# A change to a kernel

A Trainium2 kernel in Tile for eight cores. Each change is traced through the code before it is run; then its result is given, and at the end why.

## The inputs

From the reference program:

~~~python
D_MODEL = 2048
BATCH = 1
SEQ = 512
DEPTH = 1
CHUNK = 64
Q_BLOCK = 128
SB_HEADS = 8
SB_HEAD_DIM = 128
SB_WIDTH = SB_HEADS * SB_HEAD_DIM
SA_HEADS = 8
SA_HEAD_DIM = 128
SA_WIDTH = SA_HEADS * SA_HEAD_DIM
IDX_HEADS = 16
IDX_DIM = 64
TOPK_MAX = 256
RMS_EPS = 1e-6
IN_WIDTH = 4 * SB_WIDTH + 4 * SA_WIDTH + IDX_HEADS * IDX_DIM + IDX_DIM + IDX_HEADS + 2 * D_MODEL
kernel_name = "hybrid_stickbreak_dsa_gated_block"
_drawn_inputs = setup_float32
def setup_float32(seed: int = 0) -> dict:
    key = jax.random.key(0)
    ks = jax.random.split(key, 7)
    x = jax.random.normal(ks[0], (BATCH, SEQ, D_MODEL), jnp.float32)
    norm_gain = 1.0 + 0.01 * jax.random.normal(ks[1], (DEPTH, D_MODEL), jnp.float32)
    w_in = jax.random.normal(ks[2], (DEPTH, D_MODEL, IN_WIDTH), jnp.float32) * D_MODEL ** -0.5
    w_branch_sb = jax.random.normal(ks[3], (DEPTH, SB_WIDTH, D_MODEL), jnp.float32) * SB_WIDTH ** -0.5
    w_branch_sa = jax.random.normal(ks[4], (DEPTH, SA_WIDTH, D_MODEL), jnp.float32) * SA_WIDTH ** -0.5
    w_out = jax.random.normal(ks[5], (DEPTH, D_MODEL, D_MODEL), jnp.float32) * D_MODEL ** -0.5
    final_norm_gain = 1.0 + 0.01 * jax.random.normal(ks[6], (D_MODEL,), jnp.float32)
    return {"x": x, "norm_gain": norm_gain, "w_in": w_in, "w_branch_sb": w_branch_sb,
            "w_branch_sa": w_branch_sa, "w_out": w_out, "final_norm_gain": final_norm_gain}
def setup_float32(seed=0):
    import zlib
    import numpy as np
    out = dict(_drawn_inputs(seed))
    spreads = {}
    factors = {'norm_gain': 3.462, 'final_norm_gain': 5.574}
    for name, (base, spread) in spreads.items():
        noise = np.random.default_rng([zlib.crc32(name.encode()), seed]).standard_normal(out[name].shape)
        drawn = base * np.exp(spread * noise) if base else spread * noise
        out[name] = __import__('jax').numpy.asarray(drawn.astype(out[name].dtype))
    for name, factor in factors.items():
        out[name] = (out[name] * factor).astype(out[name].dtype)
    return out
def setup_inputs():
    return {k: jnp.asarray(v).astype(jnp.bfloat16) for k, v in setup_float32(0).items()}
~~~

## The kernel

This version passes the check below.

~~~python
import numpy as np
import concourse.bass as bass
from concourse import mybir
from concourse.libnrt import PhysicalAddress, get_dma_mask_from_physical
from concourse.masks import make_identity
from concourse.replica_groups import logical_to_physical_core_id
BF = mybir.dt.bfloat16
F32 = mybir.dt.float32
ACT = mybir.ActivationFunctionType
ALU = mybir.AluOpType
AX = mybir.AxisListType
GROUPS = [list(range(8))]
NEG = -1.0e30
GONE = -3.0e38
GONE_T = -2.0e38
def input_shard_spec():
    cols = ("core_a", "core_b", "hbm")
    return {
        "x": (None, cols, None),
        "w_branch_sb": (None, None, cols),
        "w_branch_sa": (None, None, cols),
        "w_out": (None, None, cols),
        "final_norm_gain": (cols,),
    }
def kernel(tc, ins, outs):
    nc = tc.nc
    x, w_in, out = ins["x"][0], ins["w_in"][0], outs[0][0]
    P, S, D, KT = 128, 512, 2048, 16
    wv_all = w_in.rearrange("(k p) c -> p k c", p=P)
    pid_s = nc.sync.partition_id()
    slopes = np.exp2(-(np.arange(8, dtype=np.float32) + 1.0))
    cst_np = np.zeros((8, P, 4), np.float32)
    cst_np[:, :, 0] = slopes[:, None]
    cst_np[:, :, 1] = (64.0 * (np.arange(8) + 1.0))[:, None]
    cst_d = nc.inline_tensor(cst_np, name="percore")
    with tc.sbuf_pool(name="const", bufs=1) as cp, tc.sbuf_pool(name="act", bufs=1) as ap, \
            tc.sbuf_pool(name="wts", bufs=4) as wp, tc.sbuf_pool(name="tmp", bufs=2) as tp, \
            tc.psum_pool(name="mm", bufs=3) as mmp, tc.psum_pool(name="tps", bufs=2) as tpp, \
            tc.psum_pool(name="at", bufs=2) as atp, tc.psum_pool(name="acc", bufs=1) as accp:
        G_SB, G_SA = 9296, 11344
        xown = tp.tile([64, D], BF, name="xown", bufs=1)
        nc.sync.dma_start(out=xown[:], in_=x[:, :])
        gnat = cp.tile([KT, P], BF, name="gnat")
        nc.sync.dma_start(out=gnat[:], in_=ins["norm_gain"][0].rearrange("(k p) -> k p", p=P))
        w_kw = cp.tile([P, KT, 80], BF, name="w_kw")
        nc.sync.dma_start(out=w_kw[:], in_=wv_all[:, :, 9216:9296])
        def load_w(col0, stride=P, after=None):
            t = wp.tile([P, KT, P], BF, tag="w", name="w_in")
            if after is not None:
                nc.gpsimd.tensor_copy(out=t[0:1, 0, 0:1], in_=after)
            nc.sync.dma_start(out=t[:], in_=wv_all[:, :, bass.ds(pid_s * stride + col0, P)])
            return t
        w_qi = wp.tile([P, KT, P], BF, tag="w", name="w_qi")
        def load_qi(k0, k1):
            nc.sync.dma_start(out=w_qi[:, k0:k1, :], in_=wv_all[:, k0:k1, bass.ds(pid_s * P + 8192, P)])
        cst = cp.tile([P, 16], F32, name="cst")
        nc.sync.dma_start(out=cst[:, 0:4], in_=cst_d[bass.ds(pid_s, 1), :, :].rearrange("o p f -> (o p) f"))
        load_qi(0, 4)
        ident = cp.tile([P, P], BF, name="ident")
        make_identity(nc, ident[:])
        ET = mybir.EngineType
        order = tc.manual_schedule(engines={ET.PE, ET.Activation, ET.DVE})
        order.__enter__()
        early = tc.manual_schedule(engines={ET.Pool, ET.SP})
        early.__enter__()
        warm = atp.tile([P, S], F32, tag="at", name="warm")
        def warmup(n):
            for _ in range(n):
                nc.tensor.matmul(warm[:, 0:P], lhsT=ident[:], rhs=ident[:], start=True, stop=True)
        warmup(10)
        xo = cp.tile([P, KT, 64], BF, name="xo")
        xops = [tpp.tile([P, 8, P], BF, tag="tps", name="xops") for _ in range(2)]
        def x_transposes(k0, k1):
            for k in range(k0, k1):
                nc.tensor.transpose(xops[k // 8][:, k % 8, 0:64], xown[:, k * P:(k + 1) * P], ident[0:64, 0:64])
        x_transposes(0, 8)
        nc.vector.tensor_copy(out=xo[:, 0:4, :], in_=xops[0][:, 0:4, 0:64])
        nc.scalar.copy(out=w_qi[0:1, 4, 0:1], in_=xops[0][0:1, 7, 0:1])
        load_qi(4, 8)
        gps = accp.tile([P, 8, P], BF, tag="acc", name="gps")
        nc.tensor.transpose(gps[:, 0, 0:KT], gnat[:], ident[0:KT, 0:KT])
        gT = cp.tile([P, KT], F32, name="gT")
        nc.vector.tensor_copy(out=gT[:], in_=gps[:, 0, 0:KT])
        x_transposes(8, 16)
        xgf = cp.tile([P, KT, 64], F32, tag="t_w_branch_sb", name="xgf")
        xg2 = cp.tile([P, 2, KT, 64], BF, name="xg2")
        for g in range(2):
            ks = slice(8 * g, 8 * g + 8)
            nc.vector.tensor_tensor(out=xgf[:, ks], in0=xops[g][:, :, 0:64],
                                    in1=gT[:, ks].unsqueeze(2).to_broadcast([P, 8, 64]), op=ALU.mult)
            nc.scalar.copy(out=xg2[:, 0, ks], in_=xgf[:, ks])
            if g == 0:
                nc.scalar.copy(out=xo[:, 4:8, :], in_=xops[0][:, 4:8, 0:64])
                nc.scalar.copy(out=w_qi[0:1, 8, 0:1], in_=xo[0:1, 4, 0:1])
                load_qi(8, 12)
        wq2 = cp.tile([P, 2, KT, P], BF, tag="big_e", name="wq2")
        def fold_wq(c):
            for j in range(5):
                if (c, j) == (1, 2):
                    nc.vector.tensor_copy(out=w_qi[0:1, 12, 0:1], in_=wq2[0:1, 1, 4, 0:1])
                    load_qi(12, 16)
                k = 4 * c + j
                if j < 4:
                    nc.vector.tensor_scalar(out=wq2[:, 0, k, :], in0=w_qi[:, k, :], scalar1=gT[:, k:k + 1],
                                            scalar2=None, op0=ALU.mult)
                if j > 0:
                    nc.vector.scalar_tensor_tensor(out=wq2[:, 1, k - 1, :], in0=w_qi[:, k - 1, :],
                                                   scalar=gT[:, k - 1:k], in1=wq2[:, 0, k - 1, :], op0=ALU.mult,
                                                   op1=ALU.subtract)
        fold_wq(0)
        nc.vector.tensor_copy(out=xo[:, 8:16, :], in_=xops[1][:, :, 0:64])
        xR = cp.tile([P, 4, 8, 4, 64], BF, tag="big_d", name="xR")
        xov = xo[:].rearrange("p (c k) f -> p c (k f)", c=4)
        with tc.collective(replica_groups=GROUPS, shared_outs=[xR[:]], sems=4, stream="x") as cc:
            def send_x(c):
                return cc.remote_dma_broadcast_einops(xR[:, c].rearrange("p r k f -> p r (k f)"), xov[:, c],
                                                      remote_sem=cc.sems[c], repeat="R p f -> S p R f")
            inc = [send_x(0), send_x(1)]
            identf = cp.tile([P, P], F32, name="identf")
            make_identity(nc, identf[:])
            onesf = cp.tile([P, P], F32, name="onesf")
            nc.gpsimd.memset(onesf[:], 1.0)
            epst = cp.tile([P, 16], F32, name="epst")
            nc.gpsimd.memset(epst[:], -0.5)
            dist = cp.tile([P, S], F32, name="dist")
            nc.gpsimd.iota(dist[:], pattern=[[-1, S]], base=384, channel_multiplier=1,
                           allow_small_or_imprecise_dtypes=True)
            kio = cp.tile([64, S], F32, name="kio")
            nc.gpsimd.iota(kio[:], pattern=[[1, S]], base=0, channel_multiplier=0, allow_small_or_imprecise_dtypes=True)
            nv = cp.tile([64, S], F32, name="nv")
            nc.gpsimd.tensor_scalar(out=nv[:], in0=kio[:], scalar1=cst[0:64, 1:2], scalar2=None, op0=ALU.is_ge)
            inc += [send_x(2), send_x(3)]
            nc.gpsimd.tensor_tensor(out=xg2[:, 1], in0=xgf[:], in1=xg2[:, 0], op=ALU.subtract)
            for c in range(4):
                cc.wait_inc(cc.sems[c], inc[c], acquire=[xR[:, c]])
        def xr(k):
            return xR[:, k // 4, :, k % 4, :]
        xT = cp.tile([P, KT, S], BF, tag="big_b", name="xT")
        def gain_x(k, eng):
            dst = xT[:, k, :].rearrange("p (r f) -> p r f", r=8)
            if eng == "v":
                nc.vector.tensor_scalar(out=dst, in0=xr(k), scalar1=gT[:, k:k + 1], scalar2=None, op0=ALU.mult)
            else:
                nc.scalar.activation(out=dst, in_=xr(k), func=ACT.Copy, scale=gT[:, k:k + 1])
        ssq_t = cp.tile([64, 16], F32, name="ssq")
        ssq = ssq_t[:, 0:1]
        sq = cp.tile([64, D], BF, tag="t_w_branch_sa", name="sq")
        nc.scalar.activation(out=sq[:], in_=xown[:], func=ACT.Square, accum_out=ssq)
        ms_t = cp.tile([64, 16], F32, name="ms")
        ms = ms_t[:, 0:1]
        rso_t = cp.tile([64, 16], F32, name="rso")
        rso = rso_t[:, 0:1]
        dg = cp.tile([64, 64], F32, name="dg")
        fold_wq(1)
        nc.vector.tensor_scalar(out=ms, in0=ssq, scalar1=1.0 / D, scalar2=1e-6, op0=ALU.mult, op1=ALU.add)
        nc.gpsimd.tensor_tensor(out=rso, in0=ms, in1=epst[0:64, 0:1], op=ALU.pow)
        kst = ap.tile([P, 8, 2, 64], BF, name="kst")
        nc.gpsimd.memset(kst[64:128, :, 1, :], 0.0)
        w_ksb = wp.tile([P, KT, P], BF, tag="w", name="w_in")
        nc.vector.tensor_copy(out=w_ksb[0:1, 0, 0:1], in_=wq2[0:1, 1, 7, 0:1])
        nc.sync.dma_start(out=w_ksb[:], in_=wv_all[:, :, bass.ds(pid_s * P + 1024, P)])
        fold_wq(2)
        nc.vector.tensor_scalar(out=dg[:], in0=identf[0:64, 0:64], scalar1=rso, scalar2=None, op0=ALU.mult)
        gain_x(2, "v")
        gain_x(3, "v")
        fold_wq(3)
        for c in range(4):
            gain_x(4 * c, "a")
            gain_x(4 * c + 1, "a")
        bias = cp.tile([P, S], F32, name="bias")
        nc.scalar.activation(out=bias[:], in_=dist[:], func=ACT.Abs, scale=cst[:, 0:1])
        esel = cp.tile([P, P], BF, name="esel")
        nc.gpsimd.tensor_scalar(out=esel[:], in0=ident[:], scalar1=NEG, scalar2=None, op0=ALU.mult)
        ipair = cp.tile([P, 64], F32, name="ipair")
        nc.gpsimd.tensor_tensor(out=ipair[:], in0=identf[:, 0:64], in1=identf[:, 64:128], op=ALU.add)
        mneg = cp.tile([64, S], F32, name="mneg")
        nc.gpsimd.tensor_scalar(out=mneg[:], in0=nv[:], scalar1=NEG, scalar2=None, op0=ALU.mult)
        warmup(15)
        pk = atp.tile([P, S], F32, tag="at", name="pk")
        def pk_half(l, k0=0, k1=KT):
            for k in range(k0, k1):
                nc.tensor.matmul(pk[0:80, 0:64], lhsT=w_kw[:, k, :], rhs=xg2[:, l, k, :],
                                 start=(l == 0 and k == 0), stop=(l == 1 and k == KT - 1))
        ps_qi = mmp.tile([P, S], F32, tag="mm", name="ps_qi")
        def qi_chunk(c):
            for k in range(4 * c, 4 * c + 4):
                for l in range(2):
                    nc.tensor.matmul(ps_qi[:], lhsT=wq2[:, l, k, :], rhs=xr(k), start=(k == 0 and l == 0),
                                     stop=(k == KT - 1 and l == 1))
        pk_half(0, 0, 8)
        qi_chunk(0)
        qi_chunk(1)
        pk_half(0, 8, KT)
        qi_chunk(2)
        pk_half(1)
        rown = cp.tile([P, 64], F32, name="rown")
        rps = atp.tile([P, S], F32, tag="at", name="rps")
        nc.tensor.matmul(rps[:, 0:64], lhsT=onesf[0:64, :], rhs=dg[:], start=True, stop=True)
        nc.vector.tensor_copy(out=rown[:], in_=rps[:, 0:64])
        kf = ap.tile([64, 64], F32, name="kf")
        nc.vector.tensor_tensor(out=kf[:], in0=pk[0:64, 0:64], in1=rown[0:64, :], op=ALU.mult)
        khl = ap.tile([64, 2, 64], BF, name="khl")
        nc.vector.tensor_copy(out=khl[:, 0, :], in_=kf[:])
        nc.vector.tensor_tensor(out=khl[:, 1, :], in0=kf[:], in1=khl[:, 0, :], op=ALU.subtract)
        wT = ap.tile([P, 2, 64], F32, name="wT")
        for d in range(2):
            nc.vector.tensor_copy(out=wT[64:80, d, :], in_=pk[64:80, 0:64])
        for k in (6, 7, 10, 11):
            gain_x(k, "v")
        qi_chunk(3)
        qhl = ap.tile([P, 2, S], BF, name="qhl")
        nc.scalar.copy(out=qhl[:, 0, :], in_=ps_qi[:])
        nc.vector.tensor_tensor(out=qhl[:, 1, :], in0=ps_qi[:], in1=qhl[:, 0, :], op=ALU.subtract)
        gain_x(14, "v")
        gain_x(15, "v")
        rbc4 = cp.tile([P, 8, 64], F32, name="rbc4")
        rbc = rbc4[:].rearrange("p r f -> p (r f)")
        qst = ap.tile([P, 8, 2, 64], BF, name="qst")
        xresT = cp.tile([P, 2, 8, 64], BF, name="xresT")
        with tc.collective(replica_groups=GROUPS, shared_outs=[qst[:], kst[:], rbc4[:], xresT[:]], sems=4,
                           stream="idx") as cc:
            i3 = cc.remote_dma_broadcast_einops(rbc4[:], rown[:], remote_sem=cc.sems[2], repeat="R p f -> S p R f")
            i1 = cc.remote_dma_broadcast_einops(kst[64:128, :, 0, :], khl[:, 0, :], remote_sem=cc.sems[0],
                                                repeat="R p f -> S p R f")
            i1 += cc.remote_dma_broadcast_einops(kst[0:64], khl[:], remote_sem=cc.sems[0],
                                                 repeat="R p l f -> S p R l f")
            i2 = 0
            for l in range(2):
                for h in range(2):
                    i2 += cc.remote_dma_broadcast_einops(
                        qst[l * 64:(l + 1) * 64, :, h, :],
                        qhl[h * 64:(h + 1) * 64, l, :].rearrange("p (s f) -> p s f", s=8),
                        remote_sem=cc.sems[1], rearrange="R p S f -> S p R f")
            cc.wait_inc(cc.sems[0], i1, acquire=[kst[:]])
            cc.wait_inc(cc.sems[1], i2, acquire=[qst[:]])
            cc.wait_inc(cc.sems[2], i3, acquire=[rbc4[:]])
            i4 = sum(cc.remote_dma_broadcast_einops(xresT[:, j], xo[:].rearrange("p (s j) f -> p j s f", s=8)[:, j],
                                                    remote_sem=cc.sems[3], rearrange="R p S f -> S p R f")
                     for j in range(2))
            cc.wait_inc(cc.sems[3], i4, acquire=[xresT[:]])
        early.__exit__(None, None, None)
        gate_mark = qhl[0:1, 1, 0:1]
        w_qsb = load_w(0, after=gate_mark)
        w_v = cp.tile([P, KT, 2, P], BF, tag="big_c", name="w_v")
        nc.gpsimd.tensor_copy(out=w_v[0:1, 0, 0, 0:1], in_=gate_mark)
        nc.sync.dma_start(out=w_v[:, :, 0, :], in_=wv_all[:, :, bass.ds(pid_s * P + 2048, P)])
        nc.gpsimd.tensor_copy(out=w_v[0:1, 0, 1, 0:1], in_=gate_mark)
        nc.sync.dma_start(out=w_v[:, :, 1, :], in_=wv_all[:, :, bass.ds(pid_s * P + 6144, P)])
        w_zsb = load_w(3072, after=gate_mark)
        w_ksa = load_w(5120, after=gate_mark)
        w_qsa = load_w(4096)
        w_zsa = load_w(7168)
        wg = [load_w((G_SB if i < 2 else G_SA) + (i % 2) * P, stride=256) for i in range(4)]
        clock = [0.0]
        deferred = []
        def defer(us, fn):
            deferred.append((clock[0] + us, len(deferred), fn))
        def run_deferred():
            while True:
                due = sorted([d for d in deferred if d[0] <= clock[0]])
                if not due:
                    return
                deferred.remove(due[0])
                due[0][2]()
        def scaled(ps, out_ap, scale=1.0):
            raw = tp.tile([P, S], F32, tag="raw", name="raw")
            nc.scalar.activation(out=raw[:], in_=ps[:], func=ACT.Copy, scale=scale)
            nc.gpsimd.tensor_tensor(out=out_ap, in0=raw[:], in1=rbc, op=ALU.mult)
        def proj(w, name, done):
            ps = mmp.tile([P, S], F32, tag="mm", name="ps_" + name)
            for k in range(KT):
                nc.tensor.matmul(ps[:], lhsT=w[:, k, :], rhs=xT[:, k, :], start=(k == 0), stop=(k == KT - 1))
                yield 0.262
            done(ps)
        HS = 128.0 ** -0.5
        res = {}
        def qk(w, name, scale):
            t = ap.tile([P, S], BF, name=name)
            res[name] = t
            return proj(w, name, lambda ps: scaled(ps, t[:], scale))
        def zproj(w, name):
            t = ap.tile([P, S], F32, name=name)
            res[name] = t
            def done(ps):
                zt = tp.tile([P, S], F32, tag="e0", name="zt")
                scaled(ps, zt[:])
                def act():
                    th = tp.tile([P, S], F32, tag="zth", name="zth")
                    nc.scalar.activation(out=th[:], in_=zt[:], func=ACT.Tanh, scale=0.5)
                    nc.gpsimd.tensor_tensor(out=th[:], in0=th[:], in1=zt[:], op=ALU.mult)
                    nc.gpsimd.tensor_tensor(out=t[:], in0=th[:], in1=zt[:], op=ALU.add)
                defer(2.0, act)
            return proj(w, name, done)
        gts = [ap.tile([P, 2, S], F32, name="gt%d" % b) for b in range(2)]
        def gate(i):
            t = gts[i // 2][:, i % 2, :]
            def done(ps):
                nc.vector.tensor_tensor(out=t, in0=ps[:], in1=rbc, op=ALU.mult)
                defer(1.5, lambda: nc.scalar.activation(out=t, in_=t, func=ACT.Tanh, scale=0.5))
            return proj(wg[i], "g%d" % i, done)
        v = ap.tile([P, 4, 2, P], BF, name="v")
        rstd = cp.tile([P, 16], F32, name="rstd")
        def vproj():
            for tp2 in range(2):
                ps = mmp.tile([P, 2, 256], F32, tag="mm", name="ps_v")
                for tt in range(2):
                    t = tp2 * 2 + tt
                    for k in range(KT):
                        nc.tensor.matmul(ps[:, tt, :], lhsT=xT[:, k, t * P:(t + 1) * P],
                                         rhs=w_v[:, k, :, :].rearrange("p a b -> p (a b)"),
                                         start=(k == 0), stop=(k == KT - 1))
                        yield 0.131
                for tt in range(2):
                    t = tp2 * 2 + tt
                    nc.scalar.activation(out=v[:, t, :, :].rearrange("p a b -> p (a b)"), in_=ps[:, tt, :],
                                         func=ACT.Copy, scale=rstd[:, t:t + 1])
        queue = [qk(w_ksb, "k_sb", 1.0), qk(w_qsb, "q_sb", HS), vproj(), zproj(w_zsb, "z_sb"),
                 qk(w_ksa, "k_sa", 1.0), qk(w_qsa, "q_sa", HS), zproj(w_zsa, "z_sa"),
                 gate(0), gate(1), gate(2), gate(3)]
        queue_left = [len(queue)]
        def fill(us):
            end = clock[0] + us
            while clock[0] < end - 0.01:
                if not queue:
                    clock[0] = end
                    run_deferred()
                    return
                try:
                    clock[0] += next(queue[0])
                except StopIteration:
                    queue.pop(0)
                run_deferred()
        def fill_until(n):
            while len(queue) > n:
                try:
                    clock[0] += next(queue[0])
                except StopIteration:
                    queue.pop(0)
                run_deferred()
        fill(2.6)
        wtp = atp.tile([P, S], F32, tag="at", name="wtp")
        nc.tensor.transpose(wtp[:, 0:16], wT[64:80, :, :].rearrange("p a b -> p (a b)"), identf[64:80, 64:80])
        wsel = ap.tile([P, 8], F32, name="wsel")
        wtv = wtp[:, 0:16].rearrange("p (j h) -> p j h", h=2)
        nc.vector.tensor_copy(out=wsel[0:64, :], in_=wtv[0:64, :, 0])
        nc.vector.tensor_copy(out=wsel[64:128, :], in_=wtv[64:128, :, 1])
        accs = ap.tile([P, S], F32, name="accs")
        for j in range(8):
            dp = atp.tile([P, S], F32, tag="at", name="dp")
            lq = qst[:, j, :, :].rearrange("p a b -> p (a b)")
            nc.tensor.matmul(dp[:], lhsT=lq, rhs=kst[:, :, 0, :], start=True, stop=False)
            nc.tensor.matmul(dp[:], lhsT=lq, rhs=kst[:, :, 1, :], start=False, stop=True)
            rl = tp.tile([P, S], F32, tag="rl", name="rl")
            nc.scalar.activation(out=rl[:], in_=dp[:], func=ACT.Relu)
            if j == 0:
                nc.vector.tensor_scalar(out=accs[:], in0=rl[:], scalar1=wsel[:, 0:1], scalar2=None, op0=ALU.mult)
            else:
                nc.vector.scalar_tensor_tensor(out=accs[:], in0=rl[:], scalar=wsel[:, j:j + 1], in1=accs[:],
                                               op0=ALU.mult, op1=ALU.add)
            fill(0.2)
        fill(1.6)
        sps = accp.tile([64, S], F32, tag="acc", name="sps")
        nc.tensor.matmul(sps[:], lhsT=ipair[:], rhs=accs[:], start=True, stop=True)
        for t in range(4):
            rsc = tp.tile([P, P], F32, tag="rsc", name="rsc")
            nc.vector.tensor_tensor_reduce(out=rsc[:], in0=rbc[:, t * P:(t + 1) * P], in1=identf[:], scale=1.0,
                                           scalar=0.0, op0=ALU.mult, op1=ALU.add, accum_out=rstd[:, t:t + 1])
        work = ap.tile([64, S], F32, name="work")
        nc.vector.tensor_tensor(out=work[:], in0=sps[:], in1=mneg[:], op=ALU.add)
        def topk_round():
            m8 = tp.tile([64, 8], F32, tag="m8", name="m8")
            nc.vector.max(out=m8[:], in_=work[:])
            nc.vector.match_replace(out=work[:], in_to_replace=m8[:], in_values=work[:], imm_value=GONE)
        osb = accp.tile([P, S], F32, tag="acc", name="osb")
        wts = {}
        def pv_transpose(pt, t, eng):
            tps = tpp.tile([P, 4, P], BF, tag="tps", name="ptps")
            for kb in range(t + 1):
                nc.tensor.transpose(tps[:, kb, :], pt[:, kb * P:(kb + 1) * P], ident[:])
            pT = tp.tile([P, 4, P], BF, tag="pT", name="pT")
            if eng == "a":
                nc.scalar.copy(out=pT[:, 0:t + 1, :], in_=tps[:, 0:t + 1, :])
            else:
                nc.vector.tensor_copy(out=pT[:, 0:t + 1, :], in_=tps[:, 0:t + 1, :])
            return pT
        def pv(pT, t, b, ops):
            for kb in range(t + 1):
                nc.tensor.matmul(ops[:, t * P:(t + 1) * P], lhsT=v[:, kb, b, :], rhs=pT[:, kb, :], start=(kb == 0),
                                 stop=(kb == t))
        def sb_first(t):
            n = (t + 1) * P
            zp = atp.tile([P, S], F32, tag="at", name="zp")
            nc.tensor.matmul(zp[:, 0:n], lhsT=res["q_sb"][:, t * P:(t + 1) * P], rhs=res["k_sb"][:, 0:n], start=True,
                             stop=True)
            kp = tp.tile([P, S], F32, tag="kp", name="kp")
            nc.scalar.activation(out=kp[:, 0:n], in_=zp[:, 0:n], func=ACT.Sigmoid, scale=-1.0)
            sg = tp.tile([P, S], F32, tag="sg", name="sg")
            nc.scalar.activation(out=sg[:, 0:n], in_=zp[:, 0:n], func=ACT.Sigmoid)
            for m, other in ((kp, 1.0), (sg, 0.0)):
                nc.gpsimd.affine_select(out=m[:, n - P:n], in_=m[:, n - P:n], pattern=[[-1, P]],
                                        compare_op=ALU.is_gt, fill=other, base=0, channel_multiplier=1)
            wts[t] = (kp, sg)
        def sb_scan(t):
            n = (t + 1) * P
            kp, sg = wts[t]
            af = tp.tile([P, S], F32, tag="af", name="af")
            nc.gpsimd.memset(af[:, n - 1:n], 1.0)
            nc.vector.tensor_tensor_scan(out=af[:, 0:n - 1][:, ::-1], data0=kp[:, 1:n][:, ::-1],
                                         data1=kp[:, 1:n][:, ::-1], initial=1.0, op0=ALU.mult, op1=ALU.bypass)
            wt = tp.tile([P, S], BF, tag="wt", name="wt")
            nc.gpsimd.tensor_tensor(out=wt[:, 0:n], in0=sg[:, 0:n], in1=af[:, 0:n], op=ALU.mult)
            wts[t] = wt
        def sb_last(t):
            pT = pv_transpose(wts[t], t, "a")
            fill(0.8)
            pv(pT, t, 0, osb)
        gob = cp.tile([P, 2, 8, S], BF, tag="big_d", name="gob")
        gosb, gosa = gob[:, 0], gob[:, 1]
        def sb_send():
            go_sb = ap.tile([P, S], BF, name="go_sb")
            nc.vector.scalar_tensor_tensor(out=go_sb[:], in0=osb[:], scalar=0.25, in1=res["z_sb"][:], op0=ALU.mult,
                                           op1=ALU.mult)
            with tc.collective(replica_groups=GROUPS, shared_outs=[gosb], sems=1, stream="osb") as cc:
                i1 = cc.remote_dma_broadcast_einops(gosb, go_sb[:], remote_sem=cc.sems[0], repeat="R p f -> S p R f")
                cc.wait_inc(cc.sems[0], i1, acquire=[gosb])
        def exp_table():
            dummy = tp.tile([1, 16], F32, tag="dummy", name="dummy")
            nc.scalar.activation(out=dummy[:], in_=epst[0:1, :], func=ACT.Exp)
        frs = {1: cp.tile([P, 2, 8, 129], F32, name="fr1")}
        plan = {4: [(sb_first, 0)], 5: [(sb_first, 1)], 6: [(sb_scan, 0), (sb_scan, 1), (sb_first, 2)],
                7: [(sb_last, 0)], 8: [(sb_scan, 2), (sb_first, 3), (sb_last, 1)], 10: [(sb_scan, 3), (sb_last, 2)],
                13: [(sb_last, 3)], 15: [(exp_table,)]}
        for i in range(16):
            topk_round()
            fill(1.5)
            for f, *args in plan.get(i, []):
                f(*args)
        msk = ap.tile([64, S], BF, name="msk")
        nc.vector.scalar_tensor_tensor(out=msk[:], in0=work[:], scalar=GONE_T, in1=nv[:], op0=ALU.is_gt, op1=ALU.max)
        mk = cp.tile([P, 9, S], BF, tag="big_e", name="mk")
        with tc.collective(replica_groups=GROUPS, shared_outs=[mk[:]], sems=1, stream="mask") as cc:
            i1 = cc.remote_dma_broadcast_einops(mk[0:64, 1:9, :], msk[:], remote_sem=cc.sems[0],
                                                repeat="R p f -> S p R f")
            i1 += cc.remote_dma_broadcast_einops(mk[64:128, 0:8, :], msk[:], remote_sem=cc.sems[0],
                                                 repeat="R p f -> S p R f")
            cc.wait_inc(cc.sems[0], i1, acquire=[mk[:]])
        sb_send()
        wb = []
        for nm in ("w_branch_sb", "w_branch_sa"):
            t = cp.tile([P, 8, 256], BF, tag="t_" + nm, name=nm)
            nc.gpsimd.tensor_copy(out=t[0:1, 0, 0:1], in_=gate_mark)
            nc.sync.dma_start(out=t[:], in_=ins[nm][0].rearrange("(k p) c -> p k c", p=P))
            wb.append(t)
        wo = cp.tile([P, KT, 256], BF, tag="big_c", name="wo")
        nc.sync.dma_start(out=wo[:], in_=ins["w_out"][0].rearrange("(k p) c -> p k c", p=P))
        fg = cp.tile([P, 256], BF, name="fg")
        nc.gpsimd.tensor_copy(out=fg[0:1, 0:1], in_=gate_mark)
        nc.sync.dma_start(out=fg[:], in_=ins["final_norm_gain"][:].partition_broadcast(P))
        fill(3.0)
        mrall = cp.tile([P, 4, 8, 2, P], BF, tag="big_a", name="mrall")
        for h in range(4):
            nc.vector.tensor_copy(out=mrall[0:1, h, 0, 0, 0:1], in_=msk[0:1, 0:1])
        for t in range(2):
            nc.vector.tensor_copy(out=frs[1][0:1, t, 0, 0:1], in_=msk[0:1, 0:1])
        osa = accp.tile([P, S], F32, tag="acc", name="osa")
        sa = {}
        def sa_logits(t):
            n = (t + 1) * P
            lp = atp.tile([P, S], F32, tag="at", name="lp")
            nc.tensor.matmul(lp[:, 0:n], lhsT=res["q_sa"][:, t * P:(t + 1) * P], rhs=res["k_sa"][:, 0:n], start=True,
                             stop=False)
            nc.tensor.matmul(lp[:, 0:n], lhsT=esel[:], rhs=mk[:, 2 * t + 1, 0:n], start=False, stop=True)
            lg = tp.tile([P, S], F32, tag="af", name="lg")
            mxt = tp.tile([P, 1], F32, tag="mxt", name="mxt")
            nc.vector.tensor_tensor_reduce(out=lg[:, 0:n], in0=lp[:, 0:n], in1=bias[:, 384 - P * t:384 - P * t + n],
                                           scale=1.0, scalar=GONE, op0=ALU.subtract, op1=ALU.max, accum_out=mxt[:])
            nmx = tp.tile([P, 1], F32, tag="nmx", name="nmx")
            nc.vector.tensor_scalar(out=nmx[:], in0=mxt[:], scalar1=-1.0, scalar2=None, op0=ALU.mult)
            pe = tp.tile([P, S], BF, tag="pe", name="pe")
            sm = tp.tile([P, 1], F32, tag="sm", name="sm")
            nc.scalar.activation(out=pe[:, 0:n], in_=lg[:, 0:n], func=ACT.Exp, bias=nmx[:], accum_out=sm[:])
            sa[t] = (pe, sm)
        def sa_norm(t):
            n = (t + 1) * P
            pe, sm = sa[t]
            rs = tp.tile([P, 1], F32, tag="rs", name="rs")
            nc.vector.reciprocal(out=rs[:], in_=sm[:])
            p2 = tp.tile([P, S], BF, tag="p2", name="p2")
            nc.vector.tensor_scalar(out=p2[:, 0:n], in0=pe[:, 0:n], scalar1=rs[:], scalar2=None, op0=ALU.mult)
            sa[t] = p2
        sa_logits(0)
        sa_logits(1)
        fill(1.6)
        sa_norm(0)
        sa_logits(2)
        sa_norm(1)
        pT0 = pv_transpose(sa[0], 0, "v")
        fill(0.5)
        sa_logits(3)
        pT1 = pv_transpose(sa[1], 1, "v")
        pv(pT0, 0, 1, osa)
        sa_norm(2)
        fill(1.0)
        pv(pT1, 1, 1, osa)
        pT2 = pv_transpose(sa[2], 2, "v")
        sa_norm(3)
        fill(1.0)
        pv(pT2, 2, 1, osa)
        pT3 = pv_transpose(sa[3], 3, "v")
        fill(0.8)
        pv(pT3, 3, 1, osa)
        go_sa = ap.tile([P, S], BF, name="go_sa")
        nc.vector.scalar_tensor_tensor(out=go_sa[:], in0=osa[:], scalar=0.25, in1=res["z_sa"][:], op0=ALU.mult,
                                       op1=ALU.mult)
        with tc.collective(replica_groups=GROUPS, shared_outs=[gosa], sems=1, stream="osa") as cc:
            i1 = cc.remote_dma_broadcast_einops(gosa, go_sa[:], remote_sem=cc.sems[0], repeat="R p f -> S p R f")
            cc.wait_inc(cc.sems[0], i1, acquire=[gosa])
        frs[0] = cp.tile([P, 2, 8, 129], F32, tag="big_e", name="fr0")
        fill_until(0)
        fill(5.0)
        dummy_s = tp.tile([1, 16], F32, tag="dummy", name="dummy_s")
        nc.scalar.activation(out=dummy_s[:], in_=onesf[0:1, 0:16], func=ACT.Sqrt)
        parts = {}
        def branch(b, q):
            ts = slice(q * P, (q + 1) * P)
            ps = mmp.tile([P, S], F32, tag="mm", name="ps_y")
            pv2 = ps[:, 0:256].rearrange("p (d f) -> p d f", d=2)
            for dt in range(2):
                for r in range(8):
                    nc.tensor.matmul(pv2[:, dt, :], lhsT=wb[b][:, r, dt * P:(dt + 1) * P], rhs=gob[:, b, r, ts],
                                     start=(r == 0), stop=(r == 7))
            t1 = tp.tile([P, 2, P], F32, tag="t%d" % b, name="t%d" % b, bufs=3 if b == 0 else 2)
            nc.vector.scalar_tensor_tensor(out=t1[:], in0=gts[b][:, :, ts], scalar=1.0, in1=pv2, op0=ALU.add,
                                           op1=ALU.mult)
            parts[b, q] = t1
        def mix(q):
            mx = ap.tile([P, 2, P], BF, name="mx%d" % q)
            nc.vector.tensor_tensor(out=mx[:], in0=parts[0, q][:], in1=parts[1, q][:], op=ALU.add)
            mr = mrall[:, q]
            with tc.collective(replica_groups=GROUPS, shared_outs=[mr], sems=1, stream="mx%d" % q) as cc:
                i1 = cc.remote_dma_broadcast_einops(mr.rearrange("p r a b -> p r (a b)"),
                                                    mx[:].rearrange("p a b -> p (a b)"), remote_sem=cc.sems[0],
                                                    repeat="R p f -> S p R f")
                cc.wait_inc(cc.sems[0], i1, acquire=[mr])
        pouts = {}
        cuts = [[(0, 256)], [(0, 128), (128, 256)], [(0, 128), (128, 256)], [(0, 128), (128, 192), (192, 256)]]
        def out_part(t, i, pool, tag):
            c0, c1 = cuts[t][i]
            ps = pool.tile([P, S], F32, tag=tag, name="ps_o")
            po = ps[:, 0:c1 - c0]
            for k in range(KT):
                nc.tensor.matmul(po, lhsT=mrall[:, t, k // 2, k % 2, :], rhs=wo[:, k, c0:c1], start=(k == 0),
                                 stop=(k == KT - 1))
                d = k - 4
                if d in (0, 1) and max(c0, d * P) < min(c1, d * P + P):
                    a, b = max(c0, d * P), min(c1, d * P + P)
                    nc.tensor.matmul(ps[:, a - c0:b - c0],
                                     lhsT=xresT[:, d, 2 * t:2 * t + 2, :].rearrange("p r f -> p (r f)"),
                                     rhs=ident[:, a - d * P:b - d * P], start=False, stop=False)
            pouts[t, i] = po
        eps8 = cp.tile([P, 4, 24], F32, name="eps8")
        for i in range(4):
            nc.gpsimd.memset(eps8[:, i, :], D * 1e-6 / (8 * (i + 1)))
        sts = [ap.tile([P, 129], F32, name="st%d" % t) for t in range(4)]
        sqs = {t: ap.tile([P, len(cuts[t])], F32, name="sq%d" % t) for t in range(1, 4)}
        frq = {t: ap.tile([P, 8, len(cuts[t])], F32, name="frq%d" % t) for t in range(1, 4)}
        sqo = ap.tile([P, 256], BF, name="sqo")
        sos = ap.tile([P, 4, 16], F32, name="sos")
        ros = ap.tile([P, 4, 16], F32, name="ros")
        s8 = ap.tile([P, 24], F32, name="s8")
        ots = [wp.tile([P, 8, 256], BF, tag="w", name="ot%d" % t) for t in range(4)]
        def squares(t, i, acc):
            c0, c1 = cuts[t][i]
            nc.scalar.activation(out=sqo[:, 0:c1 - c0], in_=pouts[t, i], func=ACT.Square, accum_out=acc)
        def weighted(t, i, st):
            c0, c1 = cuts[t][i]
            nc.vector.tensor_tensor(out=st.bitcast(BF)[:, c0:c1], in0=pouts[t, i], in1=fg[:, c0:c1], op=ALU.mult)
        def finish_stat(t):
            parts = frs[0][:, 0, :, 128] if t == 0 else frq[t][:].rearrange("p r a -> p (r a)")
            n = len(cuts[t])
            nc.vector.tensor_tensor_reduce(out=s8[:, 0:8 * n], in0=parts, in1=eps8[:, n - 1, 0:8 * n], scale=1.0,
                                           scalar=0.0, op0=ALU.add, op1=ALU.add, accum_out=sos[:, t, 0:1])
        def finish_root(t):
            nc.scalar.activation(out=sos[:, t, 1:2], in_=sos[:, t, 0:1], func=ACT.Sqrt, scale=1.0 / D)
        def finish_recip(t):
            nc.vector.reciprocal(out=ros[:, t, 0:1], in_=sos[:, t, 1:2])
        halves = [(0, 2, 3), (3, 7, 8)]
        pieces = [[(0, 6, 8)], halves, halves, [(0, 2, 2), (2, 4, 5), (5, 7, 8)]]
        def finish_scale(t, between=()):
            between = iter(between)
            ro, ot = ros[:, t, 0:1], ots[t]
            frb = frs[t // 2][:, t % 2].bitcast(BF)
            for lo, mid, hi in pieces[t]:
                for a in range(lo, mid, 2):
                    nc.vector.tensor_scalar(out=ot[:, a:a + 2], in0=frb[:, a:a + 2, 0:256], scalar1=ro, scalar2=None,
                                            op0=ALU.mult)
                    next(between, lambda: None)()
                if mid < hi:
                    nc.scalar.activation(out=ot[:, mid:hi], in_=frb[:, mid:hi, 0:256], func=ACT.Copy, scale=ro)
                nc.sync.dma_start(out=out[t * P:(t + 1) * P, lo * 256:hi * 256],
                                  in_=ot[:, lo:hi].rearrange("p a b -> p (a b)"))
        for q in range(3):
            branch(0, q)
            branch(1, q)
            mix(q)
        def routes(arm):
            me = arm.logical % 8
            phys = [logical_to_physical_core_id(arm.logical - me + r, arm.node_id_4, trn_type="TRN2")
                    for r in range(8)]
            masks = [get_dma_mask_from_physical(p, phys[0]) for p in phys]
            return me, masks, [bin(m).count("1") for m in masks], PhysicalAddress.from_phys(phys[0],
                                                                                           node_id=arm.node_id_4)
        def send(cc, dst, src, arr, loc, mask, pa):
            cc.remote_dma(dst, src, remote_sem=cc.sems[arr], pid=pa.pnc, routing_id=pa.rid, dma_engine_mask=mask,
                          local_sem=cc.sems[loc])
        def parts_of(r, lanes):
            return max(1, max(lanes[1:]) // lanes[r])
        out_part(0, 0, atp, "at")
        squares(0, 0, sts[0][:, 128:129])
        weighted(0, 0, sts[0][:])
        with tc.collective(replica_groups=GROUPS, shared_outs=[frs[0][:, 0]], sems=2, stream="f0") as cc:
            for arm in tc.SwitchCoreId([ET.Pool], n=128):
                me, masks, lanes, pa = routes(arm)
                if me == 0:
                    cc.wait_entry_barrier(synchronizes=[frs[0][:, 0]])
                    nc.gpsimd.tensor_copy(out=frs[0][:, 0, 0, :], in_=sts[0][:])
                    cc.wait_inc(cc.sems[0], sum(parts_of(r, lanes) * lanes[r] for r in range(1, 8)),
                                acquire=[frs[0][:, 0]])
                else:
                    n = parts_of(me, lanes)
                    for i in range(n):
                        ws = slice(i * 129 // n, (i + 1) * 129 // n)
                        send(cc, frs[0][:, 0, me, ws], sts[0][:, ws], 0, 1, masks[me], pa)
                    cc.wait_inc(cc.sems[1], n * lanes[me], acquire_for_writing=[sts[0][:]])
        branch(0, 3)
        branch(1, 3)
        mix(3)
        for t in range(1, 4):
            out_part(t, 0, *((atp, "at") if t < 3 else (accp, "acc")))
            out_part(t, 1, mmp, "mm")
        out_part(3, 2, tpp, "tps")
        frt = [frs[t // 2][:, t % 2] for t in range(4)]
        landing = [frs[0][:, 1], frs[1][:]] + [frq[t][:] for t in range(1, 4)]
        with tc.collective(replica_groups=GROUPS, shared_outs=landing, sems=7, stream="f") as cc, \
                tc.manual_schedule(engines={ET.Pool, ET.SP}):
            for arm in tc.SwitchCoreId([ET.Pool, ET.DVE, ET.Activation, ET.SP], n=128):
                me, masks, lanes, pa = routes(arm)
                if me == 0:
                    cc.wait_entry_barrier(synchronizes=landing)
                    def sq(t, i):
                        squares(t, i, frq[t][:, 0, i:i + 1])
                        if i == len(cuts[t]) - 1:
                            cc.wait_inc(cc.sems[2 + t], sum(lanes[1:]), acquire=[frq[t][:]])
                    def wt(t, i):
                        weighted(t, i, frt[t][:, 0])
                        if i == len(cuts[t]) - 1:
                            cc.wait_inc(cc.sems[t - 1], t * sum(lanes[1:]), acquire=[frt[t]])
                    finish_stat(0)
                    finish_root(0)
                    finish_recip(0)
                    finish_scale(0)
                    for t, i in ((1, 0), (1, 1), (2, 0)):
                        sq(t, i)
                        wt(t, i)
                    sq(2, 1)
                    finish_stat(1)
                    wt(2, 1)
                    finish_root(1)
                    finish_recip(1)
                    finish_scale(1, [lambda: None, lambda: finish_stat(2)])
                    finish_root(2)
                    sq(3, 0)
                    finish_recip(2)
                    sq(3, 1)
                    finish_scale(2, [lambda: None, lambda: sq(3, 2)])
                    wt(3, 0)
                    wt(3, 1)
                    finish_stat(3)
                    wt(3, 2)
                    finish_root(3)
                    finish_recip(3)
                    finish_scale(3)
                else:
                    def forward(t, c0, c1):
                        ws = slice(c0 // 2, c1 // 2)
                        send(cc, frt[t][:, me, ws], sts[t][:, ws], t - 1, 6, masks[me], pa)
                    def tell(t):
                        send(cc, frq[t][:, me], sqs[t][:], 2 + t, 6, masks[me], pa)
                    for i in range(2):
                        squares(1, i, sqs[1][:, i:i + 1])
                        weighted(1, i, sts[1][:])
                    tell(1)
                    forward(1, 0, 256)
                    for t in (2, 3):
                        for i, cut in enumerate(cuts[t]):
                            squares(t, i, sqs[t][:, i:i + 1])
                            if i == len(cuts[t]) - 1:
                                tell(t)
                            weighted(t, i, sts[t][:])
                            forward(t, *cut)
                    cc.wait_inc(cc.sems[6], 9 * lanes[me],
                                acquire_for_writing=[x[t][:] for x in (sts, sqs) for t in range(1, 4)])
        order.__exit__(None, None, None)
~~~

## The check

Each version is built for the chip and then run in the instruction-level simulator with its race detector on. The run must end, and the outputs must be finite and agree with the reference within bounds. A version can fail by a data race, a semaphore race, a deadlock, NaN or inf, wrong values, a read of memory that it has not written, or a refusal by the build. The simulator fills memory that was never written with NaN and refuses most reads of bytes that still belong to an earlier tile. Tile gives a tile its slot at its first write; tiles of one tag take their slots in the order in which the code first writes them, while other ready work may be reordered; a deadlock over slots is found when the kernel is built. The race detector takes semaphore waits and drains, with what follows from them, as order. Queue order serves between TensorE's matmuls and transposes, except in the row-tile case below; on another engine it does not order a compute instruction's write after an earlier compute instruction's read, whatever the distance. It also counts as data races, when nothing orders them, two engines on one PSUM bank and 32-partition quadrant, reads included; two matmuls from different row tiles of one tiling mode into one bank and quadrant; and two Pool instructions in which different Q7 cores both read or both write the same 16 partitions, the cores being counted from each operand's start partition. A wait on an engine's compute instruction covers its earlier compute instructions. Most reads of SBUF or PSUM bytes last written under another tensor's name are refused, padding included.

## Change 1, to the kernel above

~~~diff
--- before.py
+++ after.py
@@ -96,9 +96,11 @@
         wq2 = cp.tile([P, 2, KT, P], BF, tag="big_e", name="wq2")
         def fold_wq(c):
             for j in range(5):
-                if (c, j) == (1, 2):
-                    nc.vector.tensor_copy(out=w_qi[0:1, 12, 0:1], in_=wq2[0:1, 1, 4, 0:1])
+                if (c, j) == (1, 0):
+                    nc.vector.tensor_copy(out=w_qi[0:1, 12, 0:1], in_=wq2[0:1, 1, 3, 0:1])
                     load_qi(12, 16)
+                if (c, j) == (1, 3):
+                    nc.vector.tensor_copy(out=xo[:, 12:16, :], in_=xops[1][:, 4:8, 0:64])
                 k = 4 * c + j
                 if j < 4:
                     nc.vector.tensor_scalar(out=wq2[:, 0, k, :], in0=w_qi[:, k, :], scalar1=gT[:, k:k + 1],
@@ -108,7 +110,7 @@
                                                    scalar=gT[:, k - 1:k], in1=wq2[:, 0, k - 1, :], op0=ALU.mult,
                                                    op1=ALU.subtract)
         fold_wq(0)
-        nc.vector.tensor_copy(out=xo[:, 8:16, :], in_=xops[1][:, :, 0:64])
+        nc.vector.tensor_copy(out=xo[:, 8:12, :], in_=xops[1][:, 0:4, 0:64])
         xR = cp.tile([P, 4, 8, 4, 64], BF, tag="big_d", name="xR")
         xov = xo[:].rearrange("p (c k) f -> p c (k f)", c=4)
         with tc.collective(replica_groups=GROUPS, shared_outs=[xR[:]], sems=4, stream="x") as cc:
~~~

### Trace

1. Hunks in diff order.
 - `fold_wq`, first condition: moves from `(1, 2)` to `(1, 0)`. The one-element marker into `w_qi[0:1, 12, 0:1]` now reads `wq2[0:1, 1, 3, 0:1]`, and `load_qi(12, 16)` is issued earlier.
 - `fold_wq`, second condition: new at `(1, 3)`. A VectorE copy of `xops[1][:, 4:8, 0:64]` (PSUM, tag "tps") into `xo[:, 12:16, :]`.
 - After `fold_wq(0)`: the copy that wrote `xo[:, 8:16, :]` now writes only `xo[:, 8:12, :]` from `xops[1][:, 0:4, 0:64]`.
 - No semaphore count, pool tag or tile size changes.

2. Marker. Is `wq2[0:1, 1, 3]` written before it is read? In `fold_wq(0)` at j=4, k is 4, the `j > 0` branch runs and writes `wq2[:, 1, 3, :]`. This precedes `fold_wq(1)`, so the bytes exist. The marker writes one element of `w_qi` block 12 and the DMA then overwrites blocks 12 to 15, so the DMA is a write after a tracked write. That closes the marker.

3. Load against its readers. `fold_wq(1)` reads `w_qi` blocks 4 to 7 and `fold_wq(2)` 8 to 11. `fold_wq(3)` at j=0 has k=12, the first reader, and ends with k-1=15. The load stands before that in the code, so the readers get a true dependency on it. On the SP queue it still precedes the `w_ksb` load, which comes after `fold_wq(1)`. Nothing is wrong there.

4. New copy's operands. The source `xops[1][:, 4:8, 0:64]` is [128, 4, 64] bf16 in PSUM, the destination [128, 4, 64] bf16 in SBUF. The PSUM page of the Trainium skill lets VectorE read any dtype there at element alignment. The source blocks are written by `x_transposes(8, 16)`, where k=12..15 gives `xops[1]` blocks 4..7. The next "tps" tiles are in `pv_transpose`, far later, so the longer life of `xops[1]` holds no slot anyone needs yet. The operands are legal.

5. Who reads `xo` blocks 12 to 15, and when? `xov = xo[:].rearrange("p (c k) f -> p c (k f)", c=4)` makes chunk c cover blocks 4c to 4c+3. By chunk:
 - c=0: `xo[:, 0:4]`, copied by VectorE after the first transposes.
 - c=1: `xo[:, 4:8]`, copied by ScalarE in the g == 0 branch.
 - c=2: `xo[:, 8:12]`, copied after `fold_wq(0)`.
 - c=3: `xo[:, 12:16]`, copied only by the new line in `fold_wq` at (1, 3).

6. Does (1, 3) run before the send of chunk 3? `fold_wq(0)` has c=0 and cannot meet either condition. The collective "x" opens next, with `inc = [send_x(0), send_x(1)]` and then `inc += [send_x(2), send_x(3)]`. The call `fold_wq(1)` stands after that block closes, after the `dg` tile. So in the code the DMA source read of `xov[:, 3]` is recorded first, and the write of those bytes second. No wait in the printed lines can make the send follow the copy, because dependencies come from recorded order: the send has no earlier writer of blocks 12 to 15, and the copy becomes a write after that read, made to wait for the send.

7. Could older contents save it? `xo` is `cp.tile([P, KT, 64], BF, name="xo")`, one buffer, its own tag, one allocation. No other line writes blocks 12 to 15. They are either never written, or bytes of some other tile. The read is therefore of unwritten memory on every schedule and every core.

8. Consequences further on, briefly. If the read were let through, all cores' `xR[:, 3]` would carry NaN into `gain_x(12..15)` and `qi_chunk(3)`. The later `xresT` send reads only blocks that are written by then (its source is all of `xo`, after `fold_wq(1)`). Is there a cycle? The copy waits on the send, and the send waits on nothing from the copy, so no.

9. Weighing. The marker and early load hold. The certain fault is `send_x(3)` reading `xo[:, 12:16]` before its only writer; the NaN that would follow comes after it. The forecast is a refused read of never-written memory at the chunk 3 broadcast.

Verdict before the run: it reads memory that it has not written, or goes out of bounds (chance of passing: 3 in 100).

### Result

The version read memory that it had not written, or went out of bounds.

~~~text
concourse.bass_interp.WorkerFailure: Worker process crashed during simulation: 2 (exit code 1), 3 (exit code 1), 4 (exit code 1)
Worker 2 raised RuntimeError: Attempt to read data for sbuf tensor xo_150 (id: 12) accessed memory that's uninitialized
(The other workers' errors are in this exception's `raised`, and on stderr.)
~~~

## Trying a fix

Step 6 found it: "xo_150" in worker 2's message is the tile `xo`, read by `send_x(3)` before `fold_wq(1)` copies blocks 12 to 15. Its "id: 12" is no block number. Moving the `fold_wq(1)` call above the collective supplies the missing writer and keeps both markers' places.

~~~diff
--- before.py
+++ after.py
@@ -112,4 +112,5 @@
         fold_wq(0)
         nc.vector.tensor_copy(out=xo[:, 8:12, :], in_=xops[1][:, 0:4, 0:64])
+        fold_wq(1)
         xR = cp.tile([P, 4, 8, 4, 64], BF, tag="big_d", name="xR")
         xov = xo[:].rearrange("p (c k) f -> p c (k f)", c=4)
@@ -154,5 +155,4 @@
         rso = rso_t[:, 0:1]
         dg = cp.tile([64, 64], F32, name="dg")
-        fold_wq(1)
         nc.vector.tensor_scalar(out=ms, in0=ssq, scalar1=1.0 / D, scalar2=1e-6, op0=ALU.mult, op1=ALU.add)
         nc.gpsimd.tensor_tensor(out=rso, in0=ms, in1=epst[0:64, 0:1], op=ALU.pow)
~~~

The copy now precedes `send_x(3)` in the code, so the send waits for it. VectorE has no instruction between the two places of the call, so its queue order stays. The Pool queue may now wait for blocks 4 to 7 of `w_qi`, but their load needs nothing from Pool, so no cycle forms. Counts and space are unchanged. A remaining risk is an ordering effect of recording `load_qi(12, 16)` before the sends; it weighs little. Chance of passing: 91 in 100.

The patched version passed the check.

The run confirms that `send_x(3)` finds written bytes and that no deadlock or race follows; the patched version was not run on a chip. The patch cures the fault and keeps the early load and the split copy. It gives up only the freedom of `send_x(3)`, and of Pool work queued behind it, from `load_qi(4, 8)` and from the folds of `fold_wq(1)` that stand before the copy. "their load needs nothing from Pool" goes too far: the marker of `load_qi(4, 8)` reads a transpose made with `ident`, and the body of `make_identity` is not printed. The call that fills `ident` stands before the sends, so even if it runs on Pool no cycle forms. "keeps both markers' places" miscounts: in `fold_wq` the change placed one marker and one copy.

## Why change 1 failed

Dependencies follow the order in which instructions are traced, so a send waits only for writers of its source that stand before it. A broadcast with `repeat=` is a push that reads the sending core's own source. In the earlier passing kernel `nc.vector.tensor_copy(out=xo[:, 8:16, :], ...)` stood before the collective and protected these bytes.

By the code a chip would be harmed too: the copy is ordered after the send, as a write after its read, so peers would receive stale bytes in `xR[:, 3]`. Not run on a chip.

The trace in hindsight. The forecast was right, and steps 5 and 6 decided it; both hold. Step 7 left open whether the bytes were never written or belonged to another tile; the message calls them uninitialized. The patched version also bears out steps 2 to 4 in the simulator, since it keeps the moved marker, the early load and the split copy. Step 8's NaN in `gain_x` and `qi_chunk(3)` did not come up, because the read was refused first.

To carry over. When a copy that feeds a send is split and part of it moves into a helper function, find where the helper is called with the triggering arguments and check that the call is traced before the send that reads those bytes.
